# A change to a kernel

A Trainium2 kernel in raw Bass for eight cores. Each change is traced through the code before it is run; then its result is given, and at the end why.

## The inputs

From the reference program:

~~~python
D_MODEL = 4096
BATCH = 4
SEQ = 2048
DEPTH = 1
ATTN_WIDTH = D_MODEL // 2
CONV_WIDTH = D_MODEL - ATTN_WIDTH
MIX_WIDTH = ATTN_WIDTH + CONV_WIDTH
HEAD_DIM = 128
V_HEAD_DIM = 2 * HEAD_DIM
N_DIFF_HEADS = ATTN_WIDTH // V_HEAD_DIM
CONV_GROUP = 128
N_CONV_GROUPS = CONV_WIDTH // CONV_GROUP
CONV_TAPS = 31
ROPE_THETA = 500000.0
ROPE_DIM = HEAD_DIM // 4
D_FF = -(-8 * D_MODEL // (3 * 256)) * 256
Q_BLOCK = 128
Q_COLS = N_DIFF_HEADS * 2 * HEAD_DIM
K_COLS = N_DIFF_HEADS * 2 * HEAD_DIM
V_COLS = N_DIFF_HEADS * V_HEAD_DIM
GLU_COLS = 2 * CONV_WIDTH
N_IN = Q_COLS + K_COLS + V_COLS + GLU_COLS
DEEPNORM_ALPHA = (2 * DEPTH) ** 0.25
DEEPNORM_BETA = (8 * DEPTH) ** -0.25
LN_EPS = 1e-5
MAX_POS_OFFSET = 1024
kernel_name = 'hybrid_diffattn_conformer_deepnorm'
def setup_inputs(seed: int = 0) -> dict:
    key = jax.random.key(seed)
    ks = jax.random.split(key, 24)
    f32 = jnp.float32
    L, D, F = DEPTH, D_MODEL, D_FF
    def nrm(k, shape, scale):
        return jax.random.normal(k, shape, f32) * scale
    x = nrm(ks[0], (BATCH, SEQ, D), 1.0)
    offset = jax.random.randint(ks[1], (BATCH, 1), 0, MAX_POS_OFFSET, dtype=jnp.int32)
    positions = offset + jnp.arange(SEQ, dtype=jnp.int32)[None, :]
    w_in = nrm(ks[2], (L, D, N_IN), D ** -0.5)
    b_glu = nrm(ks[3], (L, GLU_COLS), 0.02)
    conv_w = nrm(ks[4], (L, CONV_TAPS, CONV_WIDTH), CONV_TAPS ** -0.5)
    conv_b = nrm(ks[5], (L, CONV_WIDTH), 0.02)
    conv_ln_g = 1.0 + nrm(ks[6], (L, CONV_WIDTH), 0.02)
    conv_ln_b = nrm(ks[7], (L, CONV_WIDTH), 0.02)
    lam_q1 = nrm(ks[8], (L, HEAD_DIM), 0.1)
    lam_k1 = nrm(ks[9], (L, HEAD_DIM), 0.1)
    lam_q2 = nrm(ks[10], (L, HEAD_DIM), 0.1)
    lam_k2 = nrm(ks[11], (L, HEAD_DIM), 0.1)
    subln_g = 1.0 + nrm(ks[12], (L, V_HEAD_DIM), 0.02)
    w_o = nrm(ks[13], (L, MIX_WIDTH, D), MIX_WIDTH ** -0.5 * DEEPNORM_BETA)
    ln1_g = 1.0 + nrm(ks[14], (L, D), 0.02)
    ln1_b = nrm(ks[15], (L, D), 0.02)
    w_gate = nrm(ks[16], (L, D, F), D ** -0.5)
    w_up = nrm(ks[17], (L, D, F), D ** -0.5)
    w_down = nrm(ks[18], (L, F, D), F ** -0.5 * DEEPNORM_BETA)
    ln2_g = 1.0 + nrm(ks[19], (L, D), 0.02)
    ln2_b = nrm(ks[20], (L, D), 0.02)
    return {'x': x, 'positions': positions, 'w_in': w_in, 'b_glu': b_glu,
            'conv_w': conv_w, 'conv_b': conv_b, 'conv_ln_g': conv_ln_g, 'conv_ln_b': conv_ln_b,
            'lam_q1': lam_q1, 'lam_k1': lam_k1, 'lam_q2': lam_q2, 'lam_k2': lam_k2,
            'subln_g': subln_g, 'w_o': w_o, 'ln1_g': ln1_g, 'ln1_b': ln1_b,
            'w_gate': w_gate, 'w_up': w_up, 'w_down': w_down, 'ln2_g': ln2_g, 'ln2_b': ln2_b}
~~~

## The kernel

This version passes the check below. Parts that the changes do not touch are left out, as marked.

~~~python
import itertools
import math
import numpy as np
import concourse.bass as bass
import concourse.mybir as mybir
from concourse.bass_utils import run_bass_kernel_spmd
F32 = mybir.dt.float32
BF16 = mybir.dt.bfloat16
I32 = mybir.dt.int32
AF = mybir.ActivationFunctionType
ALU = mybir.AluOpType
AX = mybir.AxisListType
D = 4096
S = 2048
B = 4
TA = 1088
TB = S - TA
# ... lines 18 to 20 left out
KS = 4
KL = 14
NS = (NFB - KL) // KS
NP1 = 8
ALPHA = 2.0 ** 0.25
# ... lines 26 to 30 left out
W_K = 16
# ... lines 32 to 56 left out
class Buf:
    __slots__ = ("name", "writer", "readers", "sem", "cnt", "tw", "tr", "we")
    def __init__(self, name):
        self.name = name
        self.writer = None
        self.readers = []
# ... lines 63 to 67 left out
class SemPool:
# ... lines 69 to 74 left out
    def get(self):
        if self.i == len(self.sems):
            self.sems.append(self.nc.alloc_semaphore(name=f"s{self.i}"))
# ... lines 78 to 81 left out
class Prog:
# ... lines 83 to 89 left out
        self.waited = {e: {} for e in self.eng}
# ... lines 91 to 95 left out
    def buf(self, name, dma=False):
        b = Buf(f"{name}#{self.nid}")
        self.nid += 1
        if dma:
            b.sem = self.sempool.get()
            self.dmabufs.append(b)
        return b
    def _waits(self, eng, toks):
# ... lines 104 to 108 left out
        for t in toks:
            if t is None:
                continue
            key, sem, val, src = t
# ... lines 113 to 118 left out
        for key, (sem, val) in best.items():
            w[key] = val
            out.append((sem, val))
# ... lines 122 to 136 left out
    def ready(self, reads, writes, eng="pe"):
# ... lines 138 to 143 left out
    def _time(self, eng, reads, writes, cost):
        t0 = max(self.clock[eng], self.ready(reads, writes, eng))
# ... lines 146 to 153 left out
    def op(self, eng, fn, reads=(), writes=(), cost=0.2):
        toks = self._deps(reads, writes)
        waits = self._waits(eng, toks)
        self.ecnt[eng] += 1
        tok = ("e_" + eng, self.esem[eng], self.ecnt[eng], eng)
        self.q[eng].append((waits, [fn], (self.esem[eng], 1)))
        self._time(eng, reads, writes, cost)
        self._update(tok, reads, writes)
    def snapshot(self):
        toks = []
        for e in COMPUTE:
            if self.ecnt[e]:
                toks.append(("e_" + e, self.esem[e], self.ecnt[e], "bar"))
        for b in self.dmabufs:
            if b.cnt:
                toks.append(("d_" + b.name, b.sem, b.cnt, "bar"))
        return toks
    def dma(self, queue, fns, reads, writes, owner, nbytes=0, extra=()):
        toks = self._deps(reads, writes) + list(extra)
        waits = self._waits(queue, toks)
        owner.cnt += 16 * len(fns)
        tok = ("d_" + owner.name, owner.sem, owner.cnt, "dma")
        self.q[queue].append((waits, list(fns), (owner.sem, 16)))
        t0 = max(self.clock[queue], self.ready(reads, writes, queue))
        self.clock[queue] = t0 + 0.1 * len(fns)
        if queue == "pool":
            d = max(self.dq.get(queue, 0.0), t0) + nbytes / 315e3
            t1 = d + 2.0
        else:
            d = max(self.dq.get(queue, 0.0), t0) + nbytes / 200e3
            t1 = d + 3.0
        self.dq[queue] = d
        for b in reads:
            b.tr = max(b.tr, t1)
        for b in writes:
            b.tw = t1
            b.tr = 0.0
            b.we = "dma"
        self._update(tok, reads, writes)
# ... lines 193 to 196 left out
    def fence(self, targets, toks=None):
        toks = self.snapshot() if toks is None else toks
        for e in targets:
            self.pending[e] = self.pending[e] + list(toks)
# ... lines 201 to 211 left out
def dvc(n):
    return (150.0 + 1.042 * n) * 1e-3
def acc_(n):
    return (190.0 + 0.834 * n) * 1e-3
class Mem:
# ... lines 217 to 219 left out
        self.cur = base
        self.top = top
    def at(self, name, shape, dt, off):
        n = int(np.prod(shape[1:])) * (2 if dt == BF16 else 4)
        assert off + n <= self.top, (self.tag, name, off, n, self.top)
        return self.nc.alloc_sbuf_tensor_at(self.tag + name, list(shape), dt, offset=off), (off + n + 31) // 32 * 32
    def new(self, name, shape, dt):
        t, self.cur = self.at(name, shape, dt, self.cur)
        return t
def build_variant(nc, P, env, kind):
    tag = "ab"[kind]
    T = TB if kind else TA
    XN = XB0 if kind else TA
    XO = TA - XB0 if kind else 0
    Q0 = TA if kind else 0
    KEYS = S if kind else TA
    G = T // 2
    NCH = 1 if G <= 512 else 2
    CW = G // NCH
    wst, xto, xtp, posb, cst, tmp, yt = (env[k] for k in ("wst", "xto", "xtp", "posb", "cst", "tmp", "yt"))
    kts, qts, vsd, cvd, mts, hsd, rsd, PS = (env[k] for k in ("kts", "qts", "vsd", "cvd", "mts", "hsd", "rsd", "PS"))
    M = Mem(nc, tag, (nc.sbuf_base + 63) // 64 * 64, nc.sbuf_top)
# ... lines 242 to 253 left out
    KR = [CSTb, SETb]
    SLOT0 = M.cur
    SL = [M.at(f"sl{i}", [128, 4096], BF16, SLOT0 + 8192 * i)[0] for i in range(8)]
    SLh = [[P.buf(f"sl{i}{h}", dma=True) for h in range(2)] for i in range(8)]
    XOFF = SLOT0 + 8 * 8192
    XSZ = max(32 * XN * 2, 32 * G * 4)
    ROFF = XOFF + XSZ
# ... lines 261 to 263 left out
    BK = [PS[:, 512 * i:512 * (i + 1)] for i in range(8)]
    BKb = [P.buf(f"bk{i}") for i in range(8)]
    class Ring:
# ... lines 267 to 271 left out
        def next(self):
            r = self.ids[self.i % len(self.ids)]
            self.i += 1
            return r
    ringsl = Ring(range(4))
    ringgl = Ring(range(4, 8))
    def slot_half(s, half, widx, src_half=None):
# ... lines 279 to 282 left out
    def load_slot(widx, ring=ringsl):
        s = ring.next()
        for half in range(2):
# ... lines 286 to 293 left out
    NVST = 4
    VST = [m1.new(f"vst{i}", [128, 256], BF16) for i in range(NVST)]
    VSTb = [P.buf(f"vst{i}", dma=True) for i in range(NVST)]
    if kind:
        COSP = m1.new("cosp", [128, 1024], F32)
        SINP = m1.new("sinp", [128, 1024], F32)
        COSPb = P.buf("cossinp")
        p2_start = m1.cur
    COS = m1.new("cos", [128, XN], F32)
    SIN = m1.new("sin", [128, XN], F32)
    COSb = P.buf("cossin")
    if not kind:
        p2_start = m1.cur
# ... lines 307 to 329 left out
    up = [SLh[i][h] for i in range(4) for h in range(2)]
    def sop(eng, fn, reads=(), writes=(), cost=1.2):
        P.op(eng, fn, reads=[CSTb, TMPb, SCRb] + list(reads), writes=[SCRb, SETb] + up + list(writes), cost=cost)
# ... lines 333 to 381 left out
    class Job:
# ... lines 383 to 388 left out
        def part(self, k0, k1):
# ... lines 390 to 399 left out
            rd = [XTg[g] for g in range(k0 // 4, (k1 + 3) // 4)]
# ... lines 401 to 440 left out
    def rope(b1, b2, x0, n, CO, SI, cb, dst, dlist, d0, scale):
        y1, y2 = stgi[0] % NSTG, (stgi[0] + 1) % NSTG
        stgi[0] += 2
        p1, p2 = BK[b1][:, 0:n], BK[b2][:, 0:n]
# ... lines 445 to 458 left out
    def qk(wbase, o, dram, dlist, chunks, CO, SI, cb, scale, ring, first=None, part=None):
        dst = dram[o]
# ... lines 461 to 485 left out
    def vpanel(h, tiles, ring, kmaj=False):
# ... lines 487 to 553 left out
    for half in range(2):
# ... lines 555 to 557 left out
        for _ in range(4):
# ... lines 559 to 568 left out
        if sum(2 for _ in js) >= 8:
            break
    for _ in kmajor([j for q in js for j in q[2:]]):
# ... lines 572 to 576 left out
        for _ in glu(g, gs[g], pre_done[g]):
            pump()
    ringp1 = Ring(range(4, 8))
# ... lines 580 to 599 left out
        for _ in ogen:
# ... lines 601 to 607 left out
        for _ in glu(g):
            pump()
    ringp1.ids = [0, 1, 5, 6, 7] if kind else [0, 1]
# ... lines 611 to 636 left out
    gview = lambda ap: ap.rearrange("p (c w) -> p c w", c=NCH)
    glslots = [SLh[i][h] for i in range(4, 8) for h in range(2)]
    def conv_ln():
        SB = [[2, 3], [6, 7]] if NCH == 2 else [[2], [4]]
        QB = [4, 5] if NCH == 2 else [3]
        def load(gi, g):
            P.dma("sp", [lambda e: e.dma_start(out=CV[:, g, :], in_=cvd[g, :, gi * G:(gi + 1) * G])], reads=[CVD[g]],
                  writes=[CVb[g]] + (glslots if gi == 0 else []), owner=CVb[g], nbytes=256 * G)
        def stats(gi, g):
            x = g % 2
            sb = SB[gi]
            yield ("until", P.ready([CVb[g]], [SQb[x]], "act"))
            P.op("act", lambda e: e.activation(out=SQ[x][:, :], in_=CV[:, g, :], func=AF.Square), reads=[CVb[g]], writes=[SQb[x]], cost=acc_(G))
            def fn(e):
                for c in range(NCH):
                    e.matmul(BK[sb[c]][:, 0:CW], lhsT=ONESC[:, :], rhs=CV[:, g, c * CW:(c + 1) * CW], start=(g == 0), stop=(g == 15))
                for c in range(NCH):
                    ins = e.matmul(BK[QB[c]][:, 0:CW], lhsT=ONESC[:, :], rhs=SQ[x][:, c * CW:(c + 1) * CW], start=(g == 0), stop=(g == 15))
                return ins
            rd, wr = [CVb[g], SQb[x]] + KR, [BKb[b] for b in sb + QB]
            yield rd, wr, lambda: P.op("pe", fn, reads=rd, writes=wr, cost=2 * mmc(G))
        def var(gi):
            sb = SB[gi]
            for c in range(NCH):
                cs = slice(c * CW, (c + 1) * CW)
                P.op("act", lambda e, c=c, cs=cs: e.activation(out=VAR[:, cs], in_=BK[sb[c]][:, 0:CW], func=AF.Square), reads=[BKb[sb[c]]], writes=[VARb], cost=acc_(CW))
                P.op("dve", lambda e, c=c, cs=cs: e.tensor_tensor(out=VAR[:, cs], in0=BK[QB[c]][:, 0:CW], in1=VAR[:, cs], op=ALU.subtract),
                     reads=[BKb[QB[c]], VARb], writes=[VARb], cost=dvc(CW))
            P.op("act", lambda e: e.activation(out=VAR[:, :], in_=VAR[:, :], func=AF.Sqrt, bias=EPSC[:, 0:1], scale=1.0), reads=[VARb] + KR, writes=[VARb], cost=acc_(G) + 1.4)
            P.op("dve", lambda e: e.reciprocal(out=VAR[:, :], in_=VAR[:, :]), reads=[VARb], writes=[VARb], cost=6.5e-3 * G)
        def norm(gi, g):
            x = g % 2
            sb = SB[gi]
            mean = PS[:, 512 * sb[0]:512 * (sb[-1] + 1)].rearrange("p (c w) -> p c w", c=NCH)[:, :, 0:CW]
            P.op("dve", lambda e: e.tensor_tensor(out=gview(YT[x][:, :]), in0=gview(CV[:, g, :]), in1=mean, op=ALU.subtract),
                 reads=[CVb[g]] + [BKb[b] for b in sb], writes=[YTb[x]], cost=dvc(G))
            P.op("dve", lambda e: e.tensor_tensor(out=YT[x][:, :], in0=YT[x][:, :], in1=VAR[:, :], op=ALU.mult),
                 reads=[YTb[x], VARb], writes=[YTb[x]], cost=dvc(G))
            P.op("act", lambda e: e.activation(out=MS[x][:, :], in_=YT[x][:, :], func=AF.Silu,
                                               scale=CST[:, C_CLNG + g:C_CLNG + g + 1], bias=CST[:, C_CLNB + g:C_CLNB + g + 1]),
                 reads=[YTb[x]] + KR, writes=[MSb[x]], cost=acc_(G) + 0.2)
            P.dma("sp", [lambda e: e.dma_start(out=mts[16 + g, :, gi * G:(gi + 1) * G], in_=MS[x][:, :])], reads=[MSb[x]], writes=[MTC[gi][g]], owner=MSb[x], nbytes=256 * G)
        ahead = 3
        for g in range(16 + ahead):
            if g < 16:
                while not conv_end[g]:
                    yield ("conv",)
                yield ("until", conv_end[g])
                load(0, g)
            if g >= ahead:
                yield from stats(0, g - ahead)
        yield None
        var(0)
        for g in range(16 + ahead):
            if g < 16:
                yield None
                norm(0, g)
                load(1, g)
            if g >= ahead:
                yield from stats(1, g - ahead)
        yield None
        var(1)
# ... lines 699 to 704 stand in the diff
        qe = min((q // 128 + 1) * 128, Q0 + T)
        qtiles.append((q, qe - q))
# ... lines 707 to 719 stand in the diff
    p3 = Mem(nc, tag + "p3", SLOT0 + 4 * 8192, SLOT0 + 8 * 8192)
    ER = [[p3.new(f"er{i}{m}", [128, 512], F32) for m in range(2)] for i in range(NEP)]
    PR_ = [p3.new(f"pr{i}", [128, 512], BF16) for i in range(NP_)]
# ... lines 723 to 728 stand in the diff
    PTb = [P.buf("pt") for _ in range(2)]
    SMn = ("nmx", "sum", "w", "lam", "f", "ss", "rs", "rr")
    SMb = [{n: P.buf(n) for n in SMn} for _ in range(4)]
    MTA = [P.buf(f"mta{h}") for h in range(8)]
    eri, pri, pti = [0], [0], [0]
    SPAIR = [2, 4]
    BT, BO = 6, 7
    loaded = set()
    held = [None, None]
    att_fence = [None]
    def head_load(h):
        if h in loaded or h > 7:
            return
        loaded.add(h)
# ... lines 743 to 745 left out
        def gather(dst, dram, n):
            fns = []
            for m in range(2):
                c = 2 * h + m
                o, j = c // 8, c % 8
                for r0, r1, s0 in ((0, 16, 16 * j), (16, 32, 128 + 16 * j), (32, 128, 256 + 96 * j)):
                    fns.append(lambda e, m=m, o=o, r0=r0, r1=r1, s0=s0: e.dma_start(out=dst[r0:r1, m, 0:n], in_=dram[o, s0:s0 + r1 - r0, 0:n]))
            return fns
        o = h // 4
        P.dma("sp", gather(QTH[x], qts, T), reads=QD[o], writes=[QTHb[x]], owner=QTHb[x], nbytes=512 * T, extra=ex)
        P.dma("sp", gather(KTH[x], kts, KEYS), reads=KD[o], writes=[KTHb[x]], owner=KTHb[x], nbytes=512 * KEYS, extra=ex)
        nf = KEYS // 128
        fns = [lambda e, i=i: e.dma_start(out=VH[x][:, i:i + 8, :], in_=vsd[h, 128 * i:128 * (i + 8), :].rearrange("(t p) c -> p t c", p=128))
               for i in range(0, nf, 8)]
        if KEYS % 128:
            fns.append(lambda e: e.dma_start(out=VH[x][0:KEYS % 128, nf, :], in_=vsd[h, 128 * nf:KEYS, :]))
        P.dma("sp", fns, reads=VD[h], writes=[VHb[x]], owner=VHb[x], nbytes=512 * KEYS, extra=ex)
    class Step:
        def __init__(self, h, i, idx):
            self.h, self.x = h, h % 2
            self.qs, self.nq = qtiles[i]
            self.q0 = self.qs - Q0
# ... lines 768 to 777 left out
        def qk(self, ci, p):
# ... lines 779 to 781 left out
            rd, wr = [QTHb[x], KTHb[x]] + KR, [BKb[bk], BKb[bk + 1]]
            def emit():
                diag = c0 <= self.dk0 < c0 + w
                for m in range(2):
                    def fn(e, m=m):
                        ins = e.matmul(BK[bk + m][0:nq, 0:w], lhsT=QTH[x][:, m, self.q0:self.q0 + nq], rhs=KTH[x][:, m, c0:c0 + w],
                                       start=True, stop=not diag)
                        if diag:
                            dw = self.kend - self.dk0
                            off = self.qs - self.dk0
                            ins = e.matmul(BK[bk + m][0:nq, self.dk0 - c0:self.kend - c0], lhsT=IDENT[:, off:off + nq], rhs=MASK[:, 0:dw],
                                           start=False, stop=True)
                        return ins
                    P.op("pe", fn, reads=rd, writes=[BKb[bk + m]], cost=mmc(w) + (0.08 if diag else 0))
# ... lines 796 to 814 left out
        def factors(self):
# ... lines 816 to 818 left out
            mm = sm[0:nq, 32:34]
# ... lines 820 to 851 left out
        def tr(self, ci):
# ... lines 853 to 856 left out
            rd, wr = [PRb[pr]] + KR, [BKb[BT]]
            def emit():
                def fn(e):
                    for j in range(nj):
                        kw = min(128, w - 128 * j)
                        ins = e.matmul(BK[BT][0:kw, j * 128:j * 128 + nq], lhsT=PR_[pr][0:nq, j * 128:j * 128 + kw], rhs=IDENT[0:nq, 0:nq],
                                       start=True, stop=True)
                    return ins
                P.op("pe", fn, reads=rd, writes=wr, cost=nj * 0.081)
            return rd, wr, emit
        def trout(self, ci):
# ... lines 868 to 874 left out
            src = BK[BT][0:kw, 0:nj * 128].rearrange("p (j q) -> p j q", j=nj)[:, :, 0:nq]
            P.op("act", lambda e: e.activation(out=PT[pt][0:kw, 0:nj, 0:nq], in_=src, func=AF.Copy),
                 reads=[BKb[BT]], writes=[PTb[pt]], cost=acc_(nj * nq))
        def pv(self, ci):
            x, nq = self.x, self.nq
            c0, w = self.chunks[ci]
            assert held[x] == self.h
# ... lines 882 to 884 left out
            rd, wr = [PTb[pt], VHb[x]], [BKb[BO]]
            def emit():
                def fn(e):
                    for j in range(nj):
                        kw = min(128, w - 128 * j)
                        ins = e.matmul(BK[BO][0:nq, 0:256], lhsT=PT[pt][0:kw, j, 0:nq], rhs=VH[x][0:kw, c0 // 128 + j, :],
                                       start=(ci == 0 and j == 0), stop=(lastc and j == nj - 1))
                    return ins
                P.op("pe", fn, reads=rd, writes=wr, cost=nj * mmc(256))
            return rd, wr, emit
        def post_a(self):
            nq, sm, sb, y = self.nq, self.sm, self.sb, self.y
            P.op("act", lambda e: e.activation(out=OC[y][0:nq, :], in_=BK[BO][0:nq, 0:256], func=AF.Copy),
                 reads=[BKb[BO]], writes=[OCb[y]], cost=acc_(256))
        def post_b(self):
            nq, sm, sb, y = self.nq, self.sm, self.sb, self.y
            P.op("act", lambda e: e.activation(out=ON[y][0:nq, :], in_=OC[y][0:nq, :], func=AF.Square, accum_out=sm[0:nq, 36:37]),
                 reads=[OCb[y]], writes=[ONb[y], sb["ss"]], cost=acc_(256) + 0.2)
# ... lines 903 to 908 left out
        def post_d(self):
            nq, sm, sb, y = self.nq, self.sm, self.sb, self.y
            P.op("dve", lambda e: e.scalar_tensor_tensor(out=ON[y][0:nq, :], in0=OC[y][0:nq, :], scalar=sm[0:nq, 38:39], in1=G8[0:nq, :],
                                                         op0=ALU.mult, op1=ALU.mult),
                 reads=[OCb[y], sb["rr"]] + KR, writes=[ONb[y]], cost=dvc(256) + 0.06)
        def ot(self):
            nq, y = self.nq, self.y
            rd, wr = [ONb[y]] + KR, [BKb[BT]]
            def emit():
                def fn(e):
                    for c in range(2):
                        ins = e.matmul(BK[BT][:, c * 128:c * 128 + nq], lhsT=ON[y][0:nq, c * 128:(c + 1) * 128], rhs=IDENT[0:nq, 0:nq],
                                       start=True, stop=True)
                    return ins
                P.op("pe", fn, reads=rd, writes=wr, cost=0.162)
# ... lines 924 to 936 stand in the diff
        work = []
        idx = 0
        for h in range(8):
            for i in range(len(qtiles)):
                st = Step(h, i, idx)
                idx += 1
                work += [(st, ci) for ci in range(len(st.chunks))]
# ... lines 944 to 949 stand in the diff
            p, er = slot % 2, slot % NEP
            if cur:
                if ci == 0 and st.q0 == 0:
                    if not has(st.h):
                        yield ("need", st.h)
                    head_load(st.h)
# ... lines 956 to 961 stand in the diff
                yield t.ot()
                t.otout()
            fa, facs = facs, None
            if fa:
                for f in fa[1][0]:
                    f()
            if cur:
                st.mx(ci, p)
            tq, trq = trq, []
            for t, c in tq:
                yield t.tr(c)
            if fa:
                for f in fa[1][1]:
                    f()
            nq_, norm = norm, []
            for t, stage in nq_:
                (t.post_a, t.post_b, t.post_c)[stage]()
                if stage < 2:
                    norm.append((t, stage + 1))
                else:
                    t.post_d()
                    otq.append(t)
            for t, c in pvq:
                yield t.pv(c)
                if c == len(t.chunks) - 1:
                    norm.append((t, 0))
            pvq = []
            if cur:
                st.exp(ci, p, er)
            for t, c in tq:
                t.trout(c)
                pvq.append((t, c))
            n = 0
            while comb and (n == 0 or len(comb) > 4):
                t, c = comb.pop(0)
                t.combine(c)
                trq.append((t, c))
                n += 1
                if n == 1 and len(comb) <= 4:
                    break
            if fa:
                for f in fa[1][2]:
                    f()
                comb += [(fa[0], c) for c in range(len(fa[0].chunks))]
# ... lines 1006 to 1060 stand in the diff
            self.bufs = [BKb[b] for b in banks]
            self.ap = PS[:, 512 * banks[0]:512 * (banks[-1] + 1)].rearrange("p (c w) -> p c w", c=NCH)[:, :, 0:CW]
        def mm(self, c):
            return BK[self.banks[c]][:, 0:CW]
    class Units:
        def __init__(self, groups):
            self.u = [Unit(g) for g in groups]
            self.i = 0
            self.pin = set()
        def next(self):
            while True:
                k = self.i % len(self.u)
                self.i += 1
                if k not in self.pin:
# ... lines 1075 to 1081 stand in the diff
        if nxt[0] is None:
            for r in fl[0]:
                nxt[0] = r
                break
            else:
                nxt[0] = False
        return nxt[0]
    def fill_step():
        if not fill_peek():
            return False
        nxt[0] = None
        fill_peek()
        return True
    def weave(gen):
        for ms in gen:
            if ms is None:
# ... lines 1098 to 1107 left out
            if ms[0] == "until":
                while P.clock["pe"] < ms[1] and fill_step():
                    pass
# ... lines 1111 to 1115 left out
            rd, wr, emit = ms
            while True:
                pe = P.clock["pe"]
                ra = P.ready(rd, wr)
# ... lines 1120 to 1127 left out
    if kind:
        while fill_step():
            pass
        ringp1.ids = list(range(8))
        for _ in vpanel(7, own_v, ringp1, kmaj=True):
            pass
        first = [load_slot(W_K + i) for i in range(4)]
        for _ in load_x(xtp, 1024):
            pass
        for _ in qk(W_K, 0, kts, KD[0], prev_k, COSP, SINP, COSPb, 1.0, ringp1, first):
            pass
        done.add(("pk", 0))
        ringp1.ids = [0, 1]
# ... lines 1141 to 1143 left out
    P.fence(("act", "dve"), att_fence[0])
    weave(attention())
    while fill_step():
        pass
    ringsl.ids = list(range(5))
    snap3 = P.snapshot()
    S0 = SLOT0 + 5 * 8192
    GB = (G * 4 + 31) // 32 * 32
    f0 = S0
    XRES, AST, SQC = [None] * 2, [None] * 2, [None] * 2
    for i in range(2):
        XRES[i], f0 = M.at(f"xres{i}", [128, G], F32, f0)
        AST[i], f0 = M.at(f"ast{i}", [128, G], F32, f0)
    SUMV, f0 = M.at("sumv", [128, G], F32, f0)
    SQV, f0 = M.at("sqv", [128, G], F32, f0)
    LTMP, f0 = M.at("ltmp", [128, G], F32, f0)
    HRB = KS * T * 2
    HR0 = SLOT0 + 4 * 8192
    RS0 = HR0 + 2 * HRB
    E0 = RS0 + 2 * T * 4
    assert f0 <= E0
    HID = [None] * 2
    for i in range(2):
        SQC[i], E0 = M.at(f"sqc{i}", [128, G], F32, E0)
        HID[i], E0 = M.at(f"hid{i}", [128, G], BF16, E0)
    assert E0 <= SLOT0 + 8 * 8192
    XRESb = [P.buf("xres", dma=True) for _ in range(2)]
    ASTb = [P.buf("ast", dma=True) for _ in range(2)]
    SQCb = [P.buf("sqc") for _ in range(2)]
    HIDb = [P.buf("hid", dma=True) for _ in range(2)]
    SUMVb, SQVb, LSTb = P.buf("sumv"), P.buf("sqv"), P.buf("lst")
    P.fence(("act", "dve", "sp", "pool"), snap3)
    UN = Units([[i] for i in range(8)] if NCH == 1 else [[2 * i, 2 * i + 1] for i in range(4)])
    GV = lambda t: gview(t[:, :])
    ln = dict(SUMV=SUMV, SQV=SQV, LTMP=LTMP, SQC=SQC, SUMVb=SUMVb, SQVb=SQVb, LSTb=LSTb, SQCb=SQCb)
    def ln_accum(dc, A, Ab):
        x = dc % 2
        SU, SV, SC = ln["SUMV"], ln["SQV"], ln["SQC"]
        SUb, SVb, SCb = ln["SUMVb"], ln["SQVb"], ln["SQCb"]
        if dc == 0:
            P.op("dve", lambda e: e.tensor_copy(out=SU[:, :], in_=A), reads=[Ab], writes=[SUb], cost=dvc(G / 2))
            P.op("act", lambda e: e.activation(out=SV[:, :], in_=A, func=AF.Square), reads=[Ab], writes=[SVb], cost=acc_(G))
        else:
            P.op("dve", lambda e: e.tensor_tensor(out=SU[:, :], in0=SU[:, :], in1=A, op=ALU.add), reads=[Ab, SUb], writes=[SUb], cost=dvc(G))
            P.op("act", lambda e: e.activation(out=SC[x][:, :], in_=A, func=AF.Square), reads=[Ab], writes=[SCb[x]], cost=acc_(G))
            P.op("dve", lambda e: e.tensor_tensor(out=SV[:, :], in0=SV[:, :], in1=SC[x][:, :], op=ALU.add), reads=[SCb[x], SVb], writes=[SVb], cost=dvc(G))
    def ln_mm(u, src, rd):
        def fn(e):
            for c in range(NCH):
                ins = e.matmul(u.mm(c), lhsT=ONESF[:, :], rhs=src[:, c * CW:(c + 1) * CW], start=True, stop=True)
            return ins
        P.op("pe", fn, reads=rd + KR, writes=u.bufs, cost=4 * mmc(G))
    def ln_stats():
        us, uq = UN.next(), UN.next()
        LT, LTb = ln["LTMP"], ln["LSTb"]
        ln_mm(us, ln["SUMV"], [ln["SUMVb"]])
        ln_mm(uq, ln["SQV"], [ln["SQVb"]])
        P.op("act", lambda e: e.activation(out=GV(LT), in_=us.ap, func=AF.Square), reads=us.bufs, writes=[LTb], cost=acc_(G))
        P.op("dve", lambda e: e.tensor_tensor(out=GV(LT), in0=uq.ap, in1=GV(LT), op=ALU.subtract), reads=uq.bufs + [LTb], writes=[LTb], cost=dvc(G))
        P.op("act", lambda e: e.activation(out=LT[:, :], in_=LT[:, :], func=AF.Sqrt, bias=EPSC[:, 0:1], scale=1.0), reads=[LTb] + KR, writes=[LTb], cost=acc_(G) + 1.4)
        P.op("dve", lambda e: e.reciprocal(out=uq.ap, in_=GV(LT)), reads=[LTb], writes=uq.bufs, cost=6.5e-3 * G)
        UN.pin = {UN.u.index(us), UN.u.index(uq)}
        return us, uq
    def ln_norm(A, Ab, us, uq):
# ... lines 1208 to 1214 stand in the diff
        ln_norm(A, ACCb[dc], us, uq)
        P.op("act", lambda e: e.activation(out=HB[gi][:, dc, :], in_=A, func=AF.Identity, scale=CST[:, C_LN1G + dc:C_LN1G + dc + 1],
                                           bias=CST[:, C_LN1B + dc:C_LN1B + dc + 1]), reads=[ACCb[dc]] + KR, writes=[HBb[gi][dc]], cost=acc_(G) + 0.2)
        P.op("act", lambda e: e.activation(out=AST[x][:, :], in_=A, func=AF.Identity, scale=AG1[:, dc:dc + 1], bias=AB1[:, dc:dc + 1]),
             reads=[ACCb[dc]] + KR, writes=[ASTb[x]], cost=acc_(G) + 0.2)
        P.dma("act", [lambda e: e.dma_start(out=rsd[dc, :, gi * G:(gi + 1) * G], in_=AST[x][:, :])], reads=[ASTb[x]], writes=[RSD[gi][dc]], owner=ASTb[x], nbytes=512 * G)
    def xres_load(dc, gi):
        x = dc % 2
        t0 = XO + gi * G
        P.dma("sp", [lambda e: e.dma_start(out=XRES[x][:, :], in_=xres_src[:, dc, t0:t0 + G])], reads=[], writes=[XRESb[x]], owner=XRESb[x], nbytes=512 * G)
    def wo_chunk(dc, gi):
        s = load_slot(W_O + dc)
        x = dc % 2
        if dc == 0:
            xres_load(0, gi)
        if dc < 31:
            xres_load(dc + 1, gi)
        u = UN.next()
        def fn(e):
            for kc in range(32):
                for c in range(NCH):
                    ins = e.matmul(u.mm(c), lhsT=SL[s][:, kc * 128:(kc + 1) * 128], rhs=HB[gi][:, mpos(kc), c * CW:(c + 1) * CW], start=(kc == 0), stop=(kc == 31))
            return ins
        P.op("pe", fn, reads=HBb[gi] + SLh[s], writes=u.bufs, cost=32 * NCH * mmc(CW))
        P.op("dve", lambda e: e.scalar_tensor_tensor(out=gview(ACC[:, dc, :]), in0=GV(XRES[x]), scalar=ALPHA, in1=u.ap, op0=ALU.mult, op1=ALU.add),
             reads=[XRESb[x]] + u.bufs, writes=[ACCb[dc]], cost=dvc(G))
        ln_accum(dc, ACC[:, dc, :], ACCb[dc])
    HSD = [[P.buf("hsd") for _ in range(NFB)] for _ in range(2)]
    hidi = [0]
    def GU(fb, groups):
        sg_, su = load_slot(W_GT + fb), load_slot(W_UP + fb)
        for gi in groups:
            ug, uu = UN.next(), UN.next()
            x = hidi[0] % 2
            hidi[0] += 1
            for s, u in ((sg_, ug), (su, uu)):
                for c in range(NCH):
                    def fn(e, s=s, u=u, c=c, gi=gi):
                        for kc in range(32):
                            ins = e.matmul(u.mm(c), lhsT=SL[s][:, kc * 128:(kc + 1) * 128], rhs=HB[gi][:, kc, c * CW:(c + 1) * CW], start=(kc == 0), stop=(kc == 31))
                        return ins
                    P.op("pe", fn, reads=HBb[gi] + SLh[s], writes=u.bufs, cost=32 * mmc(CW))
            P.op("act", lambda e, x=x, ug=ug: e.activation(out=GV(SQC[x]), in_=ug.ap, func=AF.Silu), reads=ug.bufs, writes=[SQCb[x]], cost=acc_(G))
            P.op("dve", lambda e, x=x, uu=uu: e.tensor_tensor(out=GV(HID[x]), in0=GV(SQC[x]), in1=uu.ap, op=ALU.mult),
# ... lines 1259 to 1273 stand in the diff
    us, uq = ln_stats()
    for k in range(NP1 - 1):
        for dc in range(32 * k // (NP1 - 1), 32 * (k + 1) // (NP1 - 1)):
            ln1_chunk(dc, us, uq, 1)
        GU(k + 1, [0])
    UN.pin = set()
    for fb in range(NP1):
        GU(fb, [1])
    NB = 2 * NCH
    YA, _ = M.at("ya", [128, 32, T], F32, XOFF)
    YAb = [P.buf(f"ya{i}") for i in range(32)]
    HR = [M.at(f"hr{i}", [128, KS, T], BF16, HR0 + HRB * i)[0] for i in range(2)]
    HRb = [P.buf(f"hr{i}", dma=True) for i in range(2)]
    YD = [P.buf(f"yd{q}", dma=True) for q in range(4)]
    bview = lambda ap: ap.rearrange("p (c w) -> p c w", c=NB)
    lnold = SLh[4] + XRESb + ASTb + [SUMVb, SQVb, LSTb]
    wide = [list(range(i, i + NB)) for i in range(0, 8, NB)]
    wi = [0]
    def hid_load(sp):
        P.dma("sp", [lambda e, fi=fi: e.dma_start(out=HR[sp % 2][:, fi, :], in_=hsd[KS * sp + fi, :, :][:, 0:T]) for fi in range(KS)],
              reads=[HSD[gi][KS * sp + fi] for gi in range(2) for fi in range(KS)], writes=[HRb[sp % 2]] + (lnold if sp < 2 else []), owner=HRb[sp % 2],
              nbytes=KS * 256 * T)
    def res_load(q):
        d0 = 8 * q
        old = ACCb if q < 2 else HBb[0] + HBb[1]
        P.dma("sp", [lambda e: e.dma_start(out=YA[:, d0:d0 + 8, :], in_=rsd[d0:d0 + 8, :, 0:T].rearrange("c p t -> p c t"))],
              reads=[RSD[gi][dc] for gi in range(2) for dc in range(d0, d0 + 8)], writes=YAb[d0:d0 + 8] + old, owner=YD[q], nbytes=8 * 512 * T)
# ... lines 1301 to 1309 left out
    order = [(sp, q) for h in range(2) for sp in range(2) for q in range(2 * h, 2 * h + 2)] + [(sp, q) for sp in range(2, NS) for q in range(4)]
    for sp, q in order:
        for _ in range(1):
            s = load_slot(W_DW + 4 * sp + q)
            for dcl in range(8):
                dc = 8 * q + dcl
                banks = wide[wi[0] % len(wide)]
                wi[0] += 1
                def fn(e, banks=banks, s=s, dcl=dcl, sp=sp):
                    for c in range(NB):
                        for fi in range(KS):
                            ins = e.matmul(BK[banks[c]][:, 0:CW], lhsT=SL[s][:, (dcl * KS + fi) * 128:(dcl * KS + fi + 1) * 128],
                                           rhs=HR[sp % 2][:, fi, c * CW:(c + 1) * CW], start=(fi == 0), stop=(fi == KS - 1))
                    return ins
                P.op("pe", fn, reads=[HRb[sp % 2], SLh[s][dcl // 4]], writes=[BKb[b] for b in banks], cost=KS * NB * mmc(CW))
                src = PS[:, 512 * banks[0]:512 * (banks[-1] + 1)].rearrange("p (c w) -> p c w", c=NB)[:, :, 0:CW]
                y = bview(YA[:, dc, :])
                P.op("dve", lambda e, src=src, y=y: e.tensor_tensor(out=y, in0=y, in1=src, op=ALU.add),
                     reads=[YAb[dc]] + [BKb[b] for b in banks], writes=[YAb[dc]], cost=dvc(T))
        if q == 3 and sp + 2 < NS:
            hid_load(sp + 2)
    HF0 = [RS0, HR0]
    HF = [M.at(f"hf{i}", [128, KL, G], BF16, HF0[i])[0] for i in range(2)]
    assert HF0[0] + KL * G * 2 <= SLOT0 + 8 * 8192 and KL * G * 2 <= 2 * HRB
    HFb = [P.buf(f"hf{i}", dma=True) for i in range(2)]
    WP = [M.at(f"wp{i}", [128, KL * 128], BF16, SLOT0 + 4096 * i)[0] for i in range(4)]
    WPb = [P.buf(f"wp{i}", dma=True) for i in range(4)]
    e0 = SLOT0 + 2 * 8192
    T2 = {}
    for n in ("s", "v", "l", "c0", "c1", "o0", "o1"):
        T2[n], e0 = M.at("t2" + n, [128, G], F32, e0)
# ... lines 1341 to 1345 left out
    ln.update(SUMV=T2["s"], SQV=T2["v"], LTMP=T2["l"], SQC=[T2["c0"], T2["c1"]], SUMVb=P.buf("s2"), SQVb=P.buf("v2"), LSTb=P.buf("l2"),
              SQCb=[P.buf("c2") for _ in range(2)])
    for gi in range(2):
        k0 = KS * NS
# ... lines 1350 to 1355 left out
        dc, x = n % 32, n % 4
# ... lines 1357 to 1369 left out
        gi, dc, x = n // 32, n % 32, n % 4
# ... lines 1371 to 1388 left out
    for dc in range(32):
        ln2_chunk(dc, us, uq, 1)
    P.barrier()
def build_program():
    nc = bass.Bass("TRN2", target_bir_lowering=False)
    dr = lambda n, s, dt, kind: nc.dram_tensor(n, s, dt, kind=kind).ap()
    env = dict(
        wst=dr("wst", [NSLOT * 128, 4096], F32, "ExternalInput"),
        xto=dr("xto", [D, TA], F32, "ExternalInput"),
# ... lines 1398 to 1401 left out
        kind=dr("kind", [1, 16], I32, "ExternalInput"),
# ... lines 1403 to 1408 left out
        rsd=dr("rsd", [32, 128, TA], F32, "Internal"),
        mts=dr("mts", [32, 128, TA], BF16, "Internal"),
        PS=nc.alloc_psum_tensor("ps", [128, 4096], F32),
# ... lines 1412 to 1414 left out
    for kind in range(2):
        pool.rewind()
        P = Prog(nc, pool)
# ... lines 1418 to 1465 left out
    for dc in range(32):
# ... lines 1467 to 1470 left out
    for sp in range(NS):
# ... lines 1472 to 1479 left out
def prep_inputs(inp):
# ... lines 1481 to 1500 left out
    for b in range(B):
        posb = np.ascontiguousarray(np.broadcast_to(pos[b][None, :], (128, S)))
        for kind in range(2):
            xto = np.zeros((D, TA), dtype=np.float32)
# ... lines 1505 to 1522 left out
~~~

## The check

Each version is built for the chip and then run in the instruction-level simulator with its race detector on. The run must end, and the outputs must be finite and agree with the reference within bounds. A version can fail by a data race, a semaphore race, a deadlock, NaN or inf, wrong values, a read of memory that it has not written, or a refusal by the build. The simulator fills memory that was never written with NaN and refuses most reads of bytes that still belong to an earlier tile.

## Change 1, to the kernel above

~~~diff
--- before.py
+++ after.py
@@ -699,6 +699,16 @@
         for g in range(16):
             yield None
             norm(1, g)
+    HB = [M.at(f"hb{i}", [128, 32, G], BF16, ROFF + 64 * G * i)[0] for i in range(2)]
+    ACC, _ = M.at("acc", [128, 32, G], F32, XOFF)
+    HBb = [[P.buf(f"hb{i}{k}") for k in range(32)] for i in range(2)]
+    MHd = [P.buf("mhd", dma=True) for _ in range(3)]
+    ACCb = [P.buf(f"acc{i}") for i in range(32)]
+    NXP = 3 if kind else 2
+    XRESPb = [P.buf("xresp", dma=True) for _ in range(NXP)]
+    RSD = [[P.buf("rsd") for _ in range(32)] for _ in range(2)]
+    mpos = lambda kc: (kc - 16) % 32
+    xres_src = xto.rearrange("(c p) t -> p c t", p=128)
     qtiles = []
     q = Q0
     while q < Q0 + T:
@@ -707,13 +717,19 @@
         q = qe
     NKT = -(-KEYS // 128)
     p2 = Mem(nc, tag + "p2", p2_start, nc.sbuf_top)
-    QTH = [p2.new(f"qth{i}", [128, 2, T], BF16) for i in range(2)]
-    KTH = [p2.new(f"kth{i}", [128, 2, KEYS], BF16) for i in range(2)]
-    VH = [p2.new(f"vh{i}", [128, NKT, 256], BF16) for i in range(2)]
-    MST = [p2.new(f"mst{i}", [128, 2, T], BF16) for i in range(2)]
+    QTH, KTH, VH, MST = [], [], [], []
+    for i in range(2):
+        QTH.append(p2.new(f"qth{i}", [128, 2, T], BF16))
+        KTH.append(p2.new(f"kth{i}", [128, 2, KEYS], BF16))
+        VH.append(p2.new(f"vh{i}", [128, NKT, 256], BF16))
+        MST.append(p2.new(f"mst{i}", [128, 2, T], BF16))
+    assert p2.cur - p2_start >= 0 and ROFF + 64 * G <= p2_start + 4 * T + 4 * KEYS + 512 * NKT + 4 * T
     ON = [p2.new(f"on{i}", [128, 256], BF16) for i in range(2)]
     SMALL = [p2.new(f"small{i}", [128, 40], F32) for i in range(4)]
     XRESP = [p2.new(f"xresp{i}", [128, G], F32) for i in range(2)]
+    if kind:
+        assert p2_start - ROFF >= 36 * G
+        XRESP.append(M.at("xresp2", [128, G], F32, ROFF + 32 * G)[0])
     NEP, NP_ = 7, 3
     PT = [p2.new(f"pt{i}", [128, 4, 128], BF16) for i in range(2)]
     OC = [None, p2.new("oc1", [128, 256], F32)]
@@ -723,6 +739,7 @@
     OC[0] = p3.new("oc0", [128, 256], F32)
     OCb = [P.buf(f"oc{i}") for i in range(2)]
     QTHb, KTHb, VHb, MSTb = ([P.buf(n, dma=True) for _ in range(2)] for n in ("qth", "kth", "vh", "mst"))
+    set0 = [QTHb[0], KTHb[0], VHb[0], MSTb[0]]
     ONb = [P.buf("on") for _ in range(2)]
     ERb = [[P.buf("er") for _ in range(2)] for _ in range(NEP)]
     PRb = [P.buf("pr") for _ in range(NP_)]
@@ -924,13 +941,23 @@
             return rd, wr, emit
         def otout(self):
             nq, y, z = self.nq, self.y, self.h % 2
-            src = BK[BT][:, 0:256].rearrange("p (c q) -> p c q", c=2)[:, :, 0:nq]
-            P.op("act", lambda e: e.activation(out=MST[z][:, :, self.q0:self.q0 + nq], in_=src, func=AF.Copy),
-                 reads=[BKb[BT]], writes=[MSTb[z]], cost=acc_(256))
+            view = BK[BT][:, 0:256].rearrange("p (c q) -> p c q", c=2)
+            n0 = min(max(G - self.q0, 0), nq) if self.h == 7 else 0
+            if n0:
+                k0 = mpos(14)
+                P.op("act", lambda e: e.activation(out=HB[0][:, k0:k0 + 2, self.q0:self.q0 + n0], in_=view[:, :, 0:n0], func=AF.Copy),
+                     reads=[BKb[BT]], writes=HBb[0][k0:k0 + 2] + set0, cost=acc_(2 * n0))
+            if n0 < nq:
+                P.op("act", lambda e: e.activation(out=MST[z][:, :, self.q0 + n0:self.q0 + nq], in_=view[:, :, n0:nq], func=AF.Copy),
+                     reads=[BKb[BT]], writes=[MSTb[z]], cost=acc_(2 * (nq - n0)))
             if self.last:
                 h = self.h
-                P.dma("sp", [lambda e: e.dma_start(out=mts[2 * h:2 * h + 2, :, 0:T].rearrange("c d t -> d c t"), in_=MST[z][:, :, :])],
+                t0 = G if h == 7 else 0
+                P.dma("sp", [lambda e: e.dma_start(out=mts[2 * h:2 * h + 2, :, t0:T].rearrange("c d t -> d c t"), in_=MST[z][:, :, t0:T])],
                       reads=[MSTb[z]], writes=[MTA[h]], owner=MSTb[z], nbytes=512 * T)
+    def mix_early():
+        P.dma("sp", [lambda e, q=q: e.dma_start(out=HB[0][:, mpos(q):mpos(q) + 7, :], in_=mts[q:q + 7, :, 0:G].rearrange("c p t -> p c t")) for q in (0, 7)],
+              reads=MTA[0:7], writes=[HBb[0][mpos(k)] for k in range(14)] + set0 + VSTb + [COSPb if kind else COSb], owner=MHd[0], nbytes=14 * 256 * G)
     need = {h: [("pk", h // 4), ("pv", h)] if kind else [("k", h // 4), ("v", h), ("q", h // 4)] for h in range(8)}
     has = lambda h: all(n in done for n in need.get(h, []))
     def attention():
@@ -944,6 +971,7 @@
         comb, trq, pvq, norm, otq = [], [], [], [], []
         facs = None
         slot = since = 0
+        early = [False]
         while slot < len(work) or comb or trq or pvq or norm or otq or facs:
             cur = work[slot] if slot < len(work) else None
             st, ci = cur if cur else (None, None)
@@ -956,6 +984,9 @@
                 since = since + 1 if st.q0 or ci else 0
                 if since >= 8 and st.h < 7 and has(st.h + 1):
                     head_load(st.h + 1)
+                if st.h == 7 and since >= 8 and MTA[6].writer is not None and not early[0]:
+                    early[0] = True
+                    mix_early()
                 yield st.qk(ci, p)
             oq, otq = otq, []
             for t in oq:
@@ -1006,55 +1037,61 @@
             if cur and ci == len(st.chunks) - 1:
                 facs = (st, st.factors())
             slot += 1
-    HB = [M.at(f"hb{i}", [128, 32, G], BF16, ROFF + 64 * G * i)[0] for i in range(2)]
-    ACC, _ = M.at("acc", [128, 32, G], F32, XOFF)
-    HBb = [[P.buf(f"hb{i}{k}") for k in range(32)] for i in range(2)]
-    MHd = [P.buf("mhd", dma=True) for _ in range(2)]
-    ACCb = [P.buf(f"acc{i}") for i in range(32)]
-    XRESPb = [P.buf("xresp", dma=True) for _ in range(2)]
-    mpos = lambda kc: (kc - 16) % 32
-    xres_src = xto.rearrange("(c p) t -> p c t", p=128)
-    def mix_load(half, gi, over=()):
+    def mix_load(half, gi, over=(), place=None):
         tsl = slice(gi * G, (gi + 1) * G)
         k0 = 16 * half
+        hb = gi if place is None else place
         rd = MTC[gi] if half else MTA
-        P.dma("sp", [lambda e, q=q: e.dma_start(out=HB[gi][:, mpos(k0 + 4 * q):mpos(k0 + 4 * q) + 4, :], in_=mts[k0 + 4 * q:k0 + 4 * q + 4, :, tsl].rearrange("c p t -> p c t"))
-                     for q in range(4)], reads=rd, writes=[HBb[gi][mpos(k)] for k in range(k0, k0 + 16)] + list(over), owner=MHd[gi], nbytes=16 * 256 * G)
-    def wo_half(gi, half, units, XR, XRb, first):
-        tsl = slice(gi * G, (gi + 1) * G)
+        P.dma("sp", [lambda e, q=q: e.dma_start(out=HB[hb][:, mpos(k0 + 4 * q):mpos(k0 + 4 * q) + 4, :], in_=mts[k0 + 4 * q:k0 + 4 * q + 4, :, tsl].rearrange("c p t -> p c t"))
+                     for q in range(4)], reads=rd, writes=[HBb[hb][mpos(k)] for k in range(k0, k0 + 16)] + list(over), owner=MHd[1 + hb], nbytes=16 * 256 * G)
+    def wo_half(gi, half, units, XR, XRb, mode):
         k0 = 16 * half
+        hb = gi if mode == "second" else 0
         s = None
         for dc in range(32):
             if dc % 2 == 0:
                 s = ringsl.next()
             hh = dc % 2
+            x = dc % len(XR)
             slot_half(s, hh, W_O + dc, half)
-            if first:
-                x = dc % 2
-                P.dma("sp", [lambda e, x=x, dc=dc: e.dma_start(out=XR[x][:, :], in_=xres_src[:, dc, XO + tsl.start:XO + tsl.stop])], reads=[], writes=[XRb[x]], owner=XRb[x],
-                      nbytes=512 * G)
-            banks = [units.next() for _ in range(NCH)] if first else None
-            u = None if first else units.next()
+            if mode != "second":
+                t0 = XO + gi * G
+                P.dma("sp", [lambda e, x=x, dc=dc, t0=t0: e.dma_start(out=XR[x][:, :], in_=xres_src[:, dc, t0:t0 + G])], reads=[], writes=[XRb[x]], owner=XRb[x], nbytes=512 * G)
+            elif gi:
+                if dc == 0:
+                    part_load(0)
+                if dc < 31:
+                    part_load(dc + 1)
+            woven = mode != "second"
+            banks = [units.next() for _ in range(NCH)] if woven else None
+            u = None if woven else units.next()
             for c in range(NCH):
-                out, ob = (BK[banks[c]][:, 0:CW], [BKb[banks[c]]]) if first else (u.mm(c), u.bufs)
+                out, ob = (BK[banks[c]][:, 0:CW], [BKb[banks[c]]]) if woven else (u.mm(c), u.bufs)
                 for k1 in range(0, 16, 4):
-                    rd = [SLh[s][hh]] + [HBb[gi][mpos(k0 + k)] for k in range(k1, k1 + 4)]
+                    rd = [SLh[s][hh]] + [HBb[hb][mpos(k0 + k)] for k in range(k1, k1 + 4)]
                     yield rd, ob
                     def fn(e, out=out, s=s, hh=hh, k1=k1, c=c):
                         for k in range(k1, k1 + 4):
                             ins = e.matmul(out, lhsT=SL[s][:, hh * 2048 + k * 128:hh * 2048 + (k + 1) * 128],
-                                           rhs=HB[gi][:, mpos(k0 + k), c * CW:(c + 1) * CW], start=(k == 0), stop=(k == 15))
+                                           rhs=HB[hb][:, mpos(k0 + k), c * CW:(c + 1) * CW], start=(k == 0), stop=(k == 15))
                         return ins
                     P.op("pe", fn, reads=rd, writes=ob, cost=4 * mmc(CW))
-                if first:
+                if woven:
                     cs = slice(c * CW, (c + 1) * CW)
-                    P.op("dve", lambda e, x=x, cs=cs, out=out, dc=dc: e.scalar_tensor_tensor(out=ACC[:, dc, cs], in0=XR[x][:, cs], scalar=ALPHA, in1=out,
-                                                                                      op0=ALU.mult, op1=ALU.add),
-                         reads=[XRb[x]] + ob, writes=[ACCb[dc]], cost=dvc(CW))
-            if not first:
+                    dst, db = (ACC[:, dc, cs], ACCb[dc]) if mode == "first" else (XR[x][:, cs], XRb[x])
+                    P.op("dve", lambda e, x=x, cs=cs, out=out, dst=dst: e.scalar_tensor_tensor(out=dst, in0=XR[x][:, cs], scalar=ALPHA, in1=out,
+                                                                                              op0=ALU.mult, op1=ALU.add),
+                         reads=[XRb[x]] + ob, writes=[db], cost=dvc(CW))
+            if mode == "memory":
+                P.dma("sp", [lambda e, x=x, dc=dc: e.dma_start(out=rsd[dc, :, G:2 * G], in_=XR[x][:, :])], reads=[XRb[x]], writes=[RSD[1][dc]], owner=XRb[x], nbytes=512 * G)
+            if mode == "second":
                 a = gview(ACC[:, dc, :])
-                P.op("dve", lambda e, a=a, u=u: e.tensor_tensor(out=a, in0=a, in1=u.ap, op=ALU.add), reads=[ACCb[dc]] + u.bufs, writes=[ACCb[dc]], cost=dvc(G))
+                i0, ib = (gview(XR[x][:, :]), [XRb[x]]) if gi else (a, [ACCb[dc]])
+                P.op("dve", lambda e, a=a, u=u, i0=i0: e.tensor_tensor(out=a, in0=i0, in1=u.ap, op=ALU.add), reads=ib + u.bufs, writes=[ACCb[dc]], cost=dvc(G))
                 ln_accum(dc, ACC[:, dc, :], ACCb[dc])
+    def part_load(dc):
+        x = dc % 2
+        P.dma("sp", [lambda e: e.dma_start(out=XRES[x][:, :], in_=rsd[dc, :, G:2 * G])], reads=[RSD[1][dc]], writes=[XRESb[x]], owner=XRESb[x], nbytes=512 * G)
     class Unit:
         def __init__(self, banks):
             self.banks = banks
@@ -1075,7 +1112,10 @@
                     return self.u[k]
     def wo_pre():
         mix_load(1, 0, RTb + STGb + VSTb + [COSPb if kind else COSb])
-        yield from wo_half(0, 1, ringp1, XRESP, XRESPb, True)
+        yield from wo_half(0, 1, ringp1, XRESP, XRESPb, "first")
+        if kind:
+            mix_load(1, 1, place=0)
+            yield from wo_half(1, 1, ringp1, XRESP, XRESPb, "memory")
     fl = [itertools.chain(ogen, () if kind else wo_pre())]
     nxt = [None]
     def fill_peek():
@@ -1208,7 +1248,6 @@
         a = gview(A)
         P.op("dve", lambda e: e.tensor_tensor(out=a, in0=a, in1=us.ap, op=ALU.subtract), reads=[Ab] + us.bufs, writes=[Ab], cost=dvc(G))
         P.op("dve", lambda e: e.tensor_tensor(out=a, in0=a, in1=uq.ap, op=ALU.mult), reads=[Ab] + uq.bufs, writes=[Ab], cost=dvc(G))
-    RSD = [[P.buf("rsd") for _ in range(32)] for _ in range(2)]
     def ln1_chunk(dc, us, uq, gi):
         x = dc % 2
         A = ACC[:, dc, :]
@@ -1259,15 +1298,23 @@
                  reads=[SQCb[x]] + uu.bufs, writes=[HIDb[x]], cost=dvc(G))
             P.dma("sp", [lambda e, x=x, gi=gi: e.dma_start(out=hsd[fb, :, gi * G:(gi + 1) * G], in_=HID[x][:, :])], reads=[HIDb[x]], writes=[HSD[gi][fb]], owner=HIDb[x],
                   nbytes=256 * G)
-    mix_load(0, 0)
-    mix_load(1, 1)
+    if not kind:
+        mix_load(1, 1)
     mix_load(0, 1)
-    for _ in wo_half(0, 0, UN, XRES, XRESb, False):
+    for _ in wo_half(0, 0, UN, XRES, XRESb, "second"):
         pass
     us, uq = ln_stats()
+    second = wo_half(1, 0, UN, XRES, XRESb, "second") if kind else None
     for dc in range(32):
         ln1_chunk(dc, us, uq, 0)
-        wo_chunk(dc, 1)
+        if kind:
+            for _ in range(4 * NCH):
+                next(second)
+        else:
+            wo_chunk(dc, 1)
+    if kind:
+        for _ in second:
+            pass
     UN.pin = set()
     ringsl.ids = list(range(4))
     GU(0, [0])
~~~

### Trace

1. The hunks in order.
- HB, ACC, MHd (now 3), XRESPb (NXP, 3 for kind 1), RSD and mpos are defined earlier.
- The p2 layout interleaves QTH/KTH/VH/MST per set. Kind 1 gains XRESP[2] at `ROFF + 32 * G`.
- `set0` lists the set 0 buffers.
- `otout` writes head 7's first G columns straight into HB[0]. The last store starts at t0.
- `mix_early` loads rows 0..13 of mts into HB[0] during head 7, gated by `early`.
- `mix_load` gains `place`. `wo_half` gains modes first, memory and second. `part_load` is new.
- `wo_pre` runs the memory mode for kind 1. The RSD definition moves.
- The tail drops `mix_load(0, 0)` and, for kind 1, interleaves the second half of gi=1 with ln1.

2. Sizes. Kind 0: T=1088, G=544, NCH=2, CW=272. Kind 1: T=960, G=480, NCH=1, CW=480. One HB position is 2G bytes: 1088 or 960. HB[0] spans ROFF to ROFF+64G. mpos(16..31)=0..15 and mpos(0..15)=16..31, so the conv half takes bytes 0..32G and the attention half takes 32G..64G.

3. Does the new assert cover HB[0] over set 0? QTH is 2·T·2=4T, KTH 4·KEYS, VH 512·NKT and MST 4T; the assert sums exactly these. HB[0] therefore never reaches set 1, which head 7 (x=1) is using. The `set0` buffers are in the writes of both `mix_early` and `otout`, so head 6's matmuls and MST[0]'s store are waited for. Closed.

4. Are all 16 attention positions of HB[0] filled before `wo_half(0, 0, ..., "second")`? `mix_early` copies q=0 (positions 16..22) and q=7 (positions 23..29). `otout` writes mpos(14)=30 and 31. For kind 0 the tile at q0=512 has nq=128 and n0=32, and the remaining 96 columns go to MST; later tiles have n0=0. The last store takes columns G..T, and `mix_load(0, 1)` reads only columns G..2G. Closed.

5. Does `mix_early` fire for kind 0? Head 7 has 9 query tiles. With 512-wide chunks their counts are 1,1,1,1,2,2,2,2,3, or 15 slots, so `since` reaches 14. Head 6's last chunk at slot s gets its factors at s+1, combines at about s+2..s+4, tr at s+5, pv at s+6, post stages to s+9 and ot at about s+10. The `since>=8` test sits before `yield t.ot()`, so the trigger comes at about s+11, inside head 7. A backlog in `comb` could shift this, but some slots remain. Closed as far as the printed lines go.

6. `next(second)` for kind 1: each dc yields four times (k1 = 0, 4, 8, 12), equal to 4·NCH. The final matmul and add run on the next resume, and the last drain loop finishes them. `ln1_chunk(dc)` reads ACC[dc] before `second` rewrites it through i0 = XRES. The first `next` issues nothing into ACC. For dc=1, `ln1_chunk(1)` is emitted before the add for dc=0 completes its turn, and both go through ACCb. Stats for gi=1 use SUMV after `ln_stats` of gi=0 has read it, through SUMVb. Closed.

7. `mix_load(1, 1, place=0)` rewrites positions 0..15 under HBb[0] after the first mode's matmuls, which read HBb[0]; the write-after-read wait is there. The destination is 0..32G, clear of XRESP[2]. Closed.

8. XRESP[2]: `M.at("xresp2", [128, G], F32, ROFF + 32 * G)` takes ROFF+15360 to ROFF+17280. Those bytes are HB[0] positions 16 and 17, which are mpos(0) and mpos(1). The assert `p2_start - ROFF >= 36 * G` keeps it below the attention sets, but does not part it from HB[0].
- First write: the SP load for dc=2. The older tenant there (SINP, under `COSPb`) was waited for on SP by the `mix_load(1, 0, RTb + ...)` issued earlier on that queue, so that edge holds.

9. Now the other side: what orders XRESP[2]'s users against `mix_early`? Its list is `writes=[HBb[0][mpos(k)] for k in range(14)] + set0 + VSTb + [COSPb if kind else COSb]`. XRESPb[2] is absent, and `wo_half` names only `XRb[x]`, never HBb[0][16] or HBb[0][17], for that scratch. Dependencies go by Buf objects, so no edge arises between the names.

10. Run it for kind 1. x=dc%3, so slot 2 serves dc=2,5,...,29 in each mode. In memory mode, dc=29 loads XRESP[2], DVE writes into it, and SP issues `rsd[29, :, G:2 * G] <- XR[2]` with owner XRb[2].
- If filling has ended when head 7 triggers `mix_early`, the store of dc=29 has no later load to wait for it. dc=30 and dc=31 use slots 0 and 1. `mix_early` waits for MTA[0..6], set0, VSTb and COSPb. None carries XRESPb[2]'s semaphore.
- If filling is still in progress, the next load of XRESP[2] and the DVE write land on positions 16 and 17 around the copy from mts, again with no wait on MHd[0].

11. Could issue order save it, both being on `sp`? The Trainium skill's DMA page says that two DMAs on one engine or queue are not ordered and that only a completion semaphore orders them. Could a wait on PE tokens for set0 cover it? Such a token can order past PE work and the DVE work that PE waited for, but does not by itself show a DMA store's completion. The first printed reader of RSD[1][29] is `part_load`, after the attention. The fence with snap3 also comes after.

12. Lines 1141 to 1143, where kind 1's filler is set up, are left out. `wo_pre` is excluded from the initial chain for kind 1 and needs conv results, ACC and p2 scratch, so it is woven with the attention or drained right after it. In the drained case XRESP[2] loads after `mix_early` would still conflict, and would damage positions 16 and 17.

13. Ranking: the HB[0]/XRESP[2] overlap has no semaphore where XRESP[2] is loaded after `mix_early`, and the detector would see that in the kind 1 program. Damaged values are possible too, but come behind the race report. The set 0 reuse, head 7's split and the interleaved second half hold. The forecast is a data race between `mix_early`'s write of HB[0] positions 16 and 17 and XRESP[2]'s traffic.

Verdict before the run: it fails with a data race (chance of passing: 8 in 100).

### Result

The version failed with a data race.

~~~text
RaceCondition: Single-core race (core 0)
WRITE(bxresp2_247) without proper synchronization with prior op WRITE(bhb0_228) that updates s59 to 16, but this WRITE only waited on s59 >= 0. Both are SDMA packets (numbered per (queue, engine) ring, over the whole run, in the order their producers registered them): prior is packets on HWDGE queue of SP (qSPDynamicHW) engines 0,1,2,3,4,5,6,7,8,9,10,11,12,13,14,15 (#324 on engine 0); current is packets on HWDGE queue of SP (qSPDynamicHW) engines 0,1,2,3,4,5,6,7,8,9,10,11,12,13,14,15 (#327 on engine 0): same ring (engine 0), but no packet from #324 up to (not including) #327 carries DMB or WB, [cut]
Prior Instruction I-114792 :  SP DMACopy out=[dt.bfloat16@bhb0_228_set+7680:[[15360, 128], [480, 7], [1, 480]]] in=[dt.bfloat16@mts_set:[[1088, 128], [139264, 7], [1, 480]]] queue=qSPDynamicHW mode=Copy oob_is_err=True cce_op=AluOpType.bypass single_packet=False ant_dge_precooked=True  update:S[s59]+=16
Current Instruction I-114797 :  SP DMACopy out=[dt.float32@bxresp2_247_set:[[480, 128], [1, 480]]] in=[dt.float32@xto_set+4039200:[[1088, 128], [1, 480]]] queue=qSPDynamicHW mode=Copy oob_is_err=True cce_op=AluOpType.bypass single_packet=False ant_dge_precooked=True  update:S[s64]+=16
~~~

## Trying a fix

Step 10's second case, with step 9's missing edge: `bxresp2_247` is `XRESP[2]`, `bhb0_228` the copy in `mix_early`. Offset 4039200 is dc=29, gi=1, with XO=64, after the copy. Only separate bytes save both; the tail of XT beyond ACC has them, once XT's readers end.

~~~diff
--- before.py
+++ after.py
@@ -729,6 +729,6 @@
     XRESP = [p2.new(f"xresp{i}", [128, G], F32) for i in range(2)]
     if kind:
-        assert p2_start - ROFF >= 36 * G
-        XRESP.append(M.at("xresp2", [128, G], F32, ROFF + 32 * G)[0])
+        assert XSZ >= 132 * G
+        XRESP.append(M.at("xresp2", [128, G], F32, XOFF + 128 * G)[0])
     NEP, NP_ = 7, 3
     PT = [p2.new(f"pt{i}", [128, 4, 128], BF16) for i in range(2)]
@@ -1112,5 +1112,5 @@
                     return self.u[k]
     def wo_pre():
-        mix_load(1, 0, RTb + STGb + VSTb + [COSPb if kind else COSb])
+        mix_load(1, 0, RTb + STGb + VSTb + [COSPb if kind else COSb] + ([XTg[g] for g in range(8)] if kind else []))
         yield from wo_half(0, 1, ringp1, XRESP, XRESPb, "first")
         if kind:
~~~

For kind 1 XSZ is 65536 bytes and ACC takes 61440, so XRESP[2]'s 1920 bytes fit before ROFF, clear of HB[0]. SP waits for XT's users in `mix_load(1, 0, ...)` before the first scratch load. YA reuses those bytes only after the snap3 fence. The risk is an unprinted tenant of that tail, a left-out form of `XTg`, or another race that the first one hid. A pass is likely. Chance of passing: 82 in 100.

The patched version passed the check.

The run confirms that separate bytes for XRESP[2] remove the race and that the check finds no further fault behind it; the patched version was not run on a chip. The patch cures the fault and keeps all three buffers and the early copy, giving up 1920 bytes of XT's tail and adding SP waits on `XTg`. "Only separate bytes save both" is too strong: holding `mix_early`'s rows 0 and 1 back until filling ends, in a load that also names `XRESPb[2]`, would also do. XT's place and `XTg`'s cover are guesses at left-out lines.

## Why change 1 failed

The code builds waits from Buf objects, not from addresses, so two tensors on the same bytes get an edge only where one access names the other's buffer, or where a fence or another wait stands between them. Before the change both XRESP buffers lay in p2, and the attention half of HB[0] was loaded by `mix_load(0, 0)`, after the fence on snap3.

A chip would be harmed. The Trainium skill's DMA page says one queue does not order two DMAs, and even in issue order the residual would overwrite mixer data that `wo_half(0, 0, ...)` reads.

The trace in hindsight. Steps 8 and 9 and the second branch of step 10 decided it and hold. The second branch of step 10, "If filling is still in progress", is the pair in the message. Step 12 rested on the left-out filler lines for kind 1; the result settles that memory mode still ran when `mix_early` was issued. The first branch of step 10, a dc=29 store left unawaited after filling ends, is not run. Step 5 estimated slots for kind 0 only; the message shows `mix_early` issued in kind 1, and the patched version, which keeps the same trigger and has no other load of those rows into HB[0], bears it out for kind 0.

To carry over. When scratch is placed at a computed offset inside another tensor and waits come from named buffers, convert the offset to that tensor's positions. Then check that every access to those positions, including newly added early loads, is ordered with the scratch's accesses, by naming its buffer or by another wait, and that neither side still needs the bytes when the other writes them.
